# A change to a kernel

A Trainium2 kernel in raw Bass. Each change is traced through the code before it is run; then its result is given, and at the end why.

## The inputs

From the reference program:

~~~python
D_MODEL = 1024
BATCH = 1
SEQ = 256
DEPTH = 2
N_MIXERS = 2
N_A_LAYERS = (DEPTH + 1) // 2
N_B_LAYERS = DEPTH // 2
GLA_HEADS = 4
GLA_DK = (D_MODEL // 2) // GLA_HEADS
GLA_DV = D_MODEL // GLA_HEADS
GLA_GATE_RANK = 16
GLA_GATE_NORM = 16.0
GLA_CHUNK = 64
GLA_QK = GLA_HEADS * GLA_DK
GLA_V = GLA_HEADS * GLA_DV
GLA_IN = 2 * GLA_QK + 2 * GLA_V + 2 * GLA_GATE_RANK
DIFF_HEADS = 8
DIFF_DH = D_MODEL // DIFF_HEADS // 2
DIFF_QK = DIFF_HEADS * 2 * DIFF_DH
DIFF_V = DIFF_HEADS * 2 * DIFF_DH
DIFF_IN = 2 * DIFF_QK + DIFF_V
Q_BLOCK = 128
REL_BUCKETS = 32
REL_MAX_DIST = 128
D_FF = 2816
EPS = 1e-6
DEPTH_2 = 4
N_MIXERS_2 = 3
N_POOL_LAYERS = (DEPTH_2 + 2) // 3
N_GDN_LAYERS = (DEPTH_2 + 1) // 3
N_MLA_LAYERS = DEPTH_2 // 3
POOL_WIDTH = 2 * D_MODEL
POOL_WINDOWS = (2, 4, 8, 16)
POOL_GROUP = POOL_WIDTH // len(POOL_WINDOWS)
GDN_HEADS = 8
GDN_DK = 128
GDN_DV = 256
GDN_CONV = 4
GDN_CHUNK = 64
GDN_QK = GDN_HEADS * GDN_DK
GDN_V = GDN_HEADS * GDN_DV
MLA_HEADS = 16
def setup_inputs(seed=0):
    out = dict(first_inputs(seed))
    for name, value in second_inputs(seed + 1).items():
        if name != "x":
            out[name + "_2"] = value
    return out
def setup_inputs(seed=0):
    import zlib
    import numpy as np
    out = dict(_drawn_inputs(seed))
    spreads = {}
    factors = {'gla_o_norm_g': 3.422,
     'diff_qk_norm_g': 3.425,
     'diff_subln_g': 5.339,
     'norm_g_2': 2.902,
     'pool_scale_2': 5.687,
     'gdn_norm_g_2': 7.823,
     'mla_q_norm_g_2': 8.0,
     'mla_kv_norm_g_2': 8.0,
     'final_g_2': 2.797}
    for name, (base, spread) in spreads.items():
        noise = np.random.default_rng([zlib.crc32(name.encode()), seed]).standard_normal(out[name].shape)
        drawn = base * np.exp(spread * noise) if base else spread * noise
        out[name] = __import__('jax').numpy.asarray(drawn.astype(out[name].dtype))
    for name, factor in factors.items():
        out[name] = (out[name] * factor).astype(out[name].dtype)
    return out
~~~

## The kernel

This version passes the check below. Parts that the changes do not touch are left out, as marked.

~~~python
from contextlib import ExitStack, contextmanager
import numpy as np
import concourse.bass as bass
from concourse import mybir
F32 = mybir.dt.float32
F32R = mybir.dt.float32r
U32 = mybir.dt.uint32
I32 = mybir.dt.int32
ALU = mybir.AluOpType
ACT = mybir.ActivationFunctionType
AX_X = mybir.AxisListType.X
P = 128
SEQ = 256
TT = SEQ // P
DM = 1024
KD = DM // P
DFF = 2816
KF = DFF // P
BANK = 512
EPS = 1e-6
SLOTS = 4
SLOT = 1024
GLA_H, GLA_DK, GLA_DV, GLA_RANK = 4, 128, 256, 16
GLA_QK, GLA_V = GLA_H * GLA_DK, GLA_H * GLA_DV
GLA_NORM = 16.0
# ... lines 26 to 29 left out
DIFF_H, DIFF_DH = 8, 64
DIFF_AHEAD = 4
REL_BUCKETS, REL_MAX_DIST = 32, 128
# ... lines 33 to 36 left out
GDN_H, GDN_DK, GDN_DV, GDN_CONV = 8, 128, 256, 4
GDN_QK, GDN_V = GDN_H * GDN_DK, GDN_H * GDN_DV
MLA_H, MLA_NOPE, MLA_ROPE, MLA_DV = 16, 128, 64, 128
# ... lines 40 to 45 left out
def shape_constants():
# ... lines 47 to 52 left out
    for n in range(LEVELS):
        s = 1 << n
        block, second = p // (2 * s), (p // s) % 2
# ... lines 56 to 59 left out
    after = (p[:, None] > p[None, :]).astype(np.float32)
# ... lines 61 to 73 left out
    half = MLA_ROPE // 2
# ... lines 75 to 77 left out
    both = pairs.sum(axis=2)
    near = np.concatenate([both[:P // 2, :, :P // 2], both[P // 2:, :, P // 2:]], axis=0)[:, :LEVELS - 1]
    parts = dict(ident=np.eye(P, dtype=np.float32), pool=heads, gla=near.reshape(P, -1), gdn=gdn, diff=hot, mla=mla)
# ... lines 81 to 84 left out
    return np.ascontiguousarray(np.concatenate(list(parts.values()), axis=1), dtype=np.float32), at
ROWS = dict(norm=0, norm2=48, scale=80, bgate=112, gla_o=120, gdn_o=122, subln=124, qk=125, conv=128, mla_q=256, mla_kv=262)
GAINS = 266
VECS = 12
HEAD = 3
ARENA = 20480
class Count:
    def __init__(self, sem, n=0):
        self.sem, self.n, self.more = sem, n, 0
    def up(self, ins, k=1):
        ins.then_inc(self.sem, k)
        self.n += k
    def wait(self, eng, back=0):
        eng.wait_ge(self.sem, self.n + self.more - back)
    def take(self, eng, k=1):
        self.n += k
        self.wait(eng)
@contextmanager
def rounds(eng, times, counts):
    start = {c: c.n for c in counts}
    with eng.Fori(0, times) as i:
        for c, per in counts.items():
            c.more = i * per
        yield i
        for c, per in counts.items():
            assert c.n - start[c] == per, (c.sem, c.n - start[c], per)
            c.n, c.more = start[c] + times * per, 0
class At:
    def __init__(self, value, like):
        self.value, self.like = value, like
def number(i):
    return i.value if isinstance(i, At) else i
def like(i):
# ... lines 118 to 124 stand in the diff
        self.n = len(self.chunks)
        self.end = [max(p for p in range(self.n) if self.chunks[p][0] == n) + 1 for n in range(len(parts))]
    def pieces(self, i, p):
        n, k, nk, w = self.chunks[p]
        return self.parts[n][3](number(i), k, nk)
    def chunk(self, i, p):
        return self.chunk0 + number(i) * self.n + p
    def half(self, n):
        return (n, 0) if self.times > 1 else (0, n)
    def odd(self, i, part=0):
        return (self.block0 + like(i) * len(self.parts) + part) % 2
    def evacuated(self, i, part=0):
        return 2 + self.evac0 + number(i) * len(self.parts) + part + 1
class Plan:
    def __init__(self, gemms):
        self.order, self.chunk_at, self.loads, self.block_at = gemms, [], [], []
        block, loads = 0, [0] * SLOTS
        evac = {"dve_evac": 0, "act_evac": 0}
        before = None
        pooled = 0
        for g in gemms:
# ... lines 146 to 156 left out
            before = g
        self.named = {g.name: g for g in gemms}
    def slot(self, g, i, p):
        return (g.chunk0 + like(i) * g.n + p) % SLOTS
# ... lines 161 to 165 left out
def linear(name, w, kt, cols, times, per, first=0, evac="dve_evac"):
    def source(i, k, nk):
        ap = w[k * P:(k + nk) * P, bass.ds(i * cols + first, cols)].rearrange("(t k) n -> k t n", k=P)
        return [(lambda s: s[:, 0:nk * cols].rearrange("p (t n) -> p t n", t=nk), ap)]
    return Gemm(name, times, [(kt, cols, per, source)], evac)
# ... lines 171 to 177 left out
def gate_up(name, w):
    half = BANK // 2
    pair = w.rearrange("k (two f) -> k two f", two=2)
    def source(i, k, nk):
        view = lambda s, n: s.rearrange("p (t h f) -> p t h f", t=2, h=2)[:, 0:nk, n, :]
        return [(lambda s, n=n: view(s, n), pair[k * P:(k + nk) * P, n, bass.ds(i * half, half)].rearrange("(t k) f -> k t f", k=P))
                for n in range(2)]
# ... lines 185 to 192 stand in the diff
    return [linear(f"{st}.u", t["pool_w_in_2"][n], KD, BANK, blocks, 2),
            linear(f"{st}.gate", t["pool_w_in_2"][n], KD, BANK, blocks, 2, first=POOL_W, evac="act_evac"),
            *[linear(f"{st}.grp{g}", t["pool_w_grp_2"][n, g], POOL_W // len(POOL_WINDOWS) // P, BANK, 1, 2)
              for g in range(len(POOL_WINDOWS))],
            linear(f"{st}.out", t["pool_w_out_2"][n], POOL_W // P, BANK, TT, 2)]
# ... lines 198 to 231 left out
def build(nc, t, out, stages):
    konst, at = t["consts"], shape_constants()[1]
    ctx = ExitStack()
    with ctx:
        def sb(name, cols, dt=F32, parts=P):
            return ctx.enter_context(nc.sbuf_tensor(name, [parts, cols], dt))
        def sem(name):
            return ctx.enter_context(nc.semaphore(name))
# ... lines 240 to 246 stand in the diff
        ident = sb("ident", P)
        gains = sb("gains", GAINS)
        stage_const = sb("stage_const", 2048)
        stat = sb("stat", 96)
        rstd = sb("rstd", TT)
        eps = sb("eps", 1)
        one = sb("one", 1)
        warm = sb("warm", 1)
        arena = sb("arena", ARENA)
        def tiles(sizes, first=0, limit=ARENA - TT * DM):
            made = {}
            for name, cols in sizes.items():
                made[name] = arena[:, first:first + cols]
                first += cols
            assert first <= limit, first
            return made
        acc = ctx.enter_context(nc.psum_tensor("acc", [P, 4 * BANK], F32))
        tp = ctx.enter_context(nc.psum_tensor("tp", [P, 2 * BANK], F32))
        mx = ctx.enter_context(nc.psum_tensor("mx", [P, 2 * BANK], F32))
        raw_loaded = [sem(f"raw_loaded{s}") for s in range(SLOTS)]
# ... lines 267 to 270 left out
        S = Sems()
# ... lines 272 to 277 left out
        for st in stages:
            gemms += PRODUCTS[st.rstrip("0123")](t, st)
        plan = Plan(gemms)
        G = plan.named
        def slot(tile, g, i, p, off=0, n=SLOT):
            first = plan.slot(g, i, p) * SLOT + off
            return tile[:, first:first + n]
# ... lines 285 to 290 stand in the diff
            if g.pooled:
                eng.wait_ge(S["pool_split"], g.pool0 + g.chunk(i, p) - g.chunk0 + 1)
            else:
                eng.wait_ge(S["split"], SLOTS + g.chunk(i, p) - g.pool0 + 1)
        def wait_used(eng, g, i, p):
            eng.wait_ge(S["chunk_used"], SLOTS + g.chunk(i, p) + 1)
        def wait_block(eng, g, i, part=0):
            wait_used(eng, g, i, g.end[part] - 1)
        def wait_evacuated(eng, g, i, part=0, back=0):
            eng.wait_ge(S[g.evac], g.evacuated(i, part) - back)
        class Feed:
            def __init__(self, chunk):
                self.chunk, self.at = chunk, 0
            def to(self, c):
                for n in range(self.at, min(c, len(plan.chunk_at))):
                    self.chunk(*plan.chunk_at[n])
                self.at = max(self.at, min(c, len(plan.chunk_at)))
            def before_evac(self, g, i, part=0, ahead=HEAD):
                self.to(g.chunk(i, g.end[part]) + ahead)
# ... lines 310 to 319 left out
        for n, st in enumerate(("pool0", "gdn", "mla", "pool1")):
            norm_gain[st] = ROWS["norm2"] + n * KD
        first_product = {st: next(g for g in gemms if g.name.split(".")[0] == st) for st in stages}
        following = dict(zip(stages, stages[1:]))
        with_consts = [st for st in stages if not st.startswith("ffn")]
# ... lines 325 to 334 stand in the diff
        def pool_view(name, first=0, n=SEQ):
            return pool_t[name].rearrange("p (c t) -> p c t", c=4)[:, :, POOL_PAD + first:POOL_PAD + first + n]
        gla_t = tiles(dict(qk=2 * TT * BANK, row=SEQ, wide=TT * 2 * GLA_RANK, kq=2 * GLA_H * SEQ,
                           v=TT * GLA_V, silu=TT * GLA_V, z=2 * GLA_H * SEQ, la=2 * GLA_H * SEQ,
                           cum=2 * GLA_H * SEQ, st=TT * GLA_H * SEQ, near=TT * GLA_H * P // 2))
        gla_t["w2"], gla_t["lrt"] = gla_t["silu"][:, 0:2 * GLA_QK], gla_t["silu"][:, 2 * GLA_QK:2 * GLA_QK + SEQ]
        diff_t = tiles(dict(qk=2 * TT * BANK, bias=TT * DIFF_H * SEQ, qt=DIFF_H * SEQ, kz=2 * DIFF_H * SEQ, v=TT * DM,
# ... lines 342 to 363 left out
        last = 2 * qkv_blocks - 4
# ... lines 365 to 404 left out
        bias_stage = stages[stages.index("diff") - 1] if "diff" in stages else None
# ... lines 406 to 427 left out
        block = ctx.enter_context(nc.Block())
        @block.sync
        def _(sp):
            see = Seen()
            sp.dma_start(ident[:, :], konst[:, at["ident"][0]:at["ident"][0] + P]).then_inc(S["ident_loaded"], 16)
            def load_chunk(g, i, p):
                if isinstance(i, At):
                    wait_split(sp, g, At(i.value - SLOTS // g.n, i.like - SLOTS // g.n), p)
                elif g.chunk(i, p) >= SLOTS:
                    wait_split(sp, *plan.chunk_at[g.chunk(i, p) - SLOTS])
                for view, ap in g.pieces(i, p):
                    sp.dma_start(view(slot(w_raw, g, i, p)), ap).then_inc(raw_loaded[plan.slot(g, i, p)], 16)
# ... lines 440 to 468 left out
        def _(pool):
            see = Seen()
            def vec(row, count, ap, c0=0, cols=P):
# ... lines 472 to 491 left out
            def stage_free(st):
                g = first_product[st].before
                if g is not None:
                    wait_evacuated(pool, g, g.times - 1)
            def consts(st, name, free=None):
# ... lines 497 to 499 left out
                else:
                    wait_evacuated(pool, free, free.times - 1)
                pool.dma_start(stage_const[:, 0:cols], konst[:, c0:c0 + cols]).then_inc(S["const_loaded"], 16)
# ... lines 503 to 509 left out
            def diff():
# ... lines 511 to 513 left out
                for dst, src in small:
                    pool.dma_start(dst, src).then_inc(S["diff_small_loaded"], 16)
                see["diff_vec_ready"].take(pool)
                pool.dma_start(bias_vec, diff_t["vec"][0:DIFF_H, :]).then_inc(S["diff_vec_stored"], 16)
# ... lines 518 to 526 left out
            def gdn():
                consts("gdn", "gdn")
                for dst, src in (("a_log", "gdn_a_log_2"), ("dt", "gdn_dt_bias_2")):
                    pool.dma_start(gdn_t[dst], t[src].to_broadcast([P, GDN_H])).then_inc(S["gdn_small_loaded"], 16)
                pool.wait_ge(S["const_loaded"], const_count["gdn"])
# ... lines 532 to 548 left out
            def mla():
# ... lines 550 to 557 left out
                def rope(src, dst):
# ... lines 559 to 561 left out
                    pool.tensor_tensor(dst[:, :, :, 0:half], tmp[:, 0], tmp[:, 1], ALU.subtract).then_inc(S["pool_step"], 1)
# ... lines 563 to 591 left out
        def _(pe):
            see = Seen()
            pe.sem_inc(S["chunk_used"], SLOTS)
            pe.wait_ge(S["ident_loaded"], 16)
            for _ in range(4):
                pe.matmul(mx[:, BANK:BANK + P], ident[:, :], ident[:, :], start=True, stop=True)
            pe.wait_ge(S["norm_rows_loaded"], 16)
# ... lines 599 to 607 stand in the diff
                u = see["tp_ready"].n % 2
                for src, col in pairs:
                    last = pe.transpose(bank(tp, u, col, P), src, ident[:, :])
                see["tp_ready"].up(last)
                see["tp_free"].n += 1
# ... lines 613 to 617 left out
            def wait_bank(g, i, part):
                n = like(i) * len(g.parts) + part
                if n < 2 and not isinstance(i, At):
                    if g.block0 + n >= 2:
                        wait_evacuated(pe, *plan.block_at[g.block0 + n - 2])
                else:
                    wait_evacuated(pe, g, i, part, back=2)
            def product(g, i, xt, part=0, k0=0, need=None, between=None, only=None):
                if only is None or only == min(p for p in range(g.n) if g.chunks[p][0] == part):
                    wait_bank(g, i, part)
                kt, w = g.parts[part][0:2]
                for p, (n, k, nk, _) in enumerate(g.chunks):
                    if n != part or only not in (None, p):
                        continue
                    pe.wait_ge(S["rounded"], g.chunk(i, p) + 1)
                    x_of = {}
                    for kk in range(nk):
                        if need is not None and kk % 2 == 0:
                            need(k + kk)
                        hi, lo, tile = xt(k + kk) if callable(xt) else (*xt, k0 + k + kk)
                        b_hi = slot(w_hi, g, i, p, kk * w, w)
                        for t in (hi, lo):
                            for tok in range(TT):
                                x_of[kk, tok] = hi[:, tile * SEQ + tok * P:tile * SEQ + (tok + 1) * P]
                                pe.matmul(acc_of(g, i, part, tok, 0, w), t[:, tile * SEQ + tok * P:tile * SEQ + (tok + 1) * P], b_hi,
                                          start=t is hi and k + kk == 0, stop=False)
                    wait_split(pe, g, i, p)
                    for kk in range(nk):
                        for tok in range(TT):
                            last = pe.matmul(acc_of(g, i, part, tok, 0, w), x_of[kk, tok], slot(w_lo, g, i, p, kk * w, w),
                                             start=False, stop=k + kk == kt - 1)
                    last.then_inc(S["chunk_used"], 1)
                    if between is not None:
                        between(p)
            def product_t(g, i, need=None, between=None):
# ... lines 653 to 655 left out
                for p, (_, k, nk, _) in enumerate(g.chunks):
                    pe.wait_ge(S["rounded"], g.chunk(i, p) + 1)
# ... lines 658 to 669 left out
                    last.then_inc(S["chunk_used"], 1)
                    if between is not None:
                        between(p)
            def narrow(g, need=None):
                wait_bank(g, 0, 0)
                pe.wait_ge(S["rounded"], g.chunk(0, 0) + 1)
# ... lines 676 to 685 left out
                last.then_inc(S["chunk_used"], 1)
            def turn_narrow(g, src):
                wait_evacuated(pe, g, 0)
                w = g.parts[0][1]
                see["tp_free"].wait(pe, back=1)
# ... lines 691 to 704 left out
            def norm(st):
                late = (1, 2) if first_product[st].n > 1 else ()
                turn_x(st, [u for u in range(KD // 2) if (st, u) not in norm_units and u - 1 not in late])
                def need(k):
                    u = k // 2
                    if u in late:
                        turn_x(st, [u + 1])
                    turned(norm_units[st, u])
                return need
            def finish(g, xt, need=None, between=None, first=0):
                st = following.get(g.name.split(".")[0])
                for p in range(first, g.n):
                    product(g, 0, xt, need=need, between=between, only=p)
                product(g, 1, xt, between=lambda p: turn_x(st, (0, 1)) if p == 1 and st else None)
# ... lines 719 to 722 left out
                product(g, 0, xt, part=1, only=g.n - 2, need=need)
                if st:
                    turn_x(st, (0, 1))
                product(g, 0, xt, part=1, only=g.n - 1, need=need)
            def last_of(u0):
# ... lines 728 to 756 stand in the diff
                y = pool_t["y"]
                def row(p):
                    if p == 2:
                        see["pool_wide_ready"].take(pe)
                        for tok in range(TT):
# ... lines 762 to 780 left out
            def gla():
                need = norm("gla")
                lr_g, q_g, k_g, v0_g, g_g, v1_g, out_g = (G[f"gla.{n}"] for n in ("lr", "q", "k", "v0", "g", "v1", "out"))
                lrt, w2, qk, kq, v, st, wide = (gla_t[n] for n in ("lrt", "w2", "qk", "kq", "v", "st", "wide"))
                narrow(lr_g, need)
                def row():
# ... lines 787 to 791 left out
                def gates_of(j):
# ... lines 793 to 796 left out
                    if d == 1:
                        see["tp_free"].wait(pe, back=1)
# ... lines 799 to 814 left out
                def turn_qk(i, hp):
# ... lines 816 to 818 left out
                    if j < 2:
                        see["tp_free"].wait(pe, back=1)
# ... lines 821 to 911 left out
                u0 = see["tp_ready"].n
# ... lines 913 to 924 left out
            def diff():
# ... lines 926 to 996 left out
            def gdn():
# ... lines 998 to 1006 left out
                def after_conv(u):
# ... lines 1008 to 1010 left out
                    if u < 2 * qk_blocks:
                        kind, h0 = u // qk_blocks, u % qk_blocks * 2
# ... lines 1013 to 1157 left out
                u0 = see["tp_ready"].n
# ... lines 1159 to 1286 left out
        def _(act):
            see = Seen()
            act.sem_inc(S["act_evac"], 2)
            act.dma_start(rows[0:norm_rows, 0:P], t["norm_g"].rearrange("a b (k p) -> (a b k) p", p=P)).then_inc(S["norm_rows_loaded"], 16)
            step = see["act_step"]
            def round_chunk(g, i, p):
                n = g.chunks[p][2] * g.chunks[p][3]
                act.wait_ge(raw_loaded[plan.slot(g, i, p)], plan.loaded(g, i, p))
                act.wait_ge(S["chunk_used"], g.chunk(i, p) + 1)
                act.activation(slot(w_hi, g, i, p, 0, n), slot(w_raw, g, i, p, 0, n), ACT.Copy).then_inc(S["rounded"], 1)
            feed = Feed(round_chunk)
            def hi_part(dst, k, gain=None):
                see["tp_ready"].take(act)
                u = (see["tp_ready"].n - 1) % 2
                hi = dst[0]
                if gain is None:
                    last = act.activation(hi[:, bass.ds(k * SEQ, BANK)], bank(tp, u), ACT.Copy)
                else:
                    for c in range(2):
                        last = act.activation(hi[:, (k + c) * SEQ:(k + c + 1) * SEQ], bank(tp, u, c * SEQ, SEQ), ACT.Copy,
                                              scale=gains[:, gain(k + c):gain(k + c) + 1])
                see["turned_hi"].up(last)
# ... lines 1309 to 1323 left out
            def norm(st):
                if first_product[st].before is None:
                    see["gains_ready"].take(act)
                    for u in range(KD // 2):
                        norm_part(st, [u])
                        feed.to(u + 1)
                    squares(st)
                    return
                g = first_product[st]
                if st not in begun:
                    norm_part(st, (0, 1))
                if g.n == 1:
                    act.activation(warm[:, :], eps[:, :], ACT.Sqrt)
                    norm_part(st, (2, 3))
                    feed.to(g.chunk0 + SLOTS)
                    squares(st)
                    return
                feed.to(g.chunk0 + SLOTS)
                squares(st)
                norm_part(st, (2,))
                feed.to(g.chunk0 + SLOTS + 1)
                norm_part(st, (3,))
            def finish(g):
                feed.before_evac(g, 0)
                st = following.get(g.name.split(".")[0])
                if st:
                    feed.to(g.chunk(1, 0) + SLOTS + 1)
                    norm_part(st, (0, 1))
                    begun.add(st)
                if g is gemms[-1]:
                    feed.to(g.chunk(1, 0) + SLOTS + 1)
                    wait_evacuated(act, g, 0)
                    half_squares(0)
                    act.activation(warm[:, :], eps[:, :], ACT.Sqrt)
                feed.before_evac(g, 1)
# ... lines 1359 to 1370 left out
            def last_norm():
# ... lines 1372 to 1378 left out
                see["stat_ready"].up(last)
                see["rstd_ready"].take(act)
                for tok in range(TT):
                    see["out_ready0"].up(act.activation(last_t["out"][:, tok * DM:tok * DM + BANK], last_t["xg"][:, tok * BANK:(tok + 1) * BANK],
                                                        ACT.Copy, scale=rstd[:, tok:tok + 1]))
# ... lines 1384 to 1416 stand in the diff
            def scaled_evac(g, i, dst, width, func, first=0):
                wait_block(act, g, i)
                w = g.parts[0][1]
                for tok in range(TT):
# ... lines 1421 to 1452 left out
            def gla():
# ... lines 1454 to 1502 left out
                down, up = -1.0 / GLA_NORM, 1.0 / GLA_NORM
# ... lines 1504 to 1528 left out
                def quadrants(n):
                    s_n = 1 << n
                    for tok in range(TT):
                        act.wait_ge(S["gla_s_ready"], TT * (n + 1) + tok + 1)
                        for b in range(P // (2 * s_n)):
                            for a in range(2):
                                rows, into = 2 * s_n * b + s_n * a, 2 * s_n * b + s_n * (1 - a)
# ... lines 1536 to 1622 left out
            def diff():
# ... lines 1624 to 1693 left out
            def gdn():
# ... lines 1695 to 1744 left out
                def silu(u):
                    cols = slice(u % 2 * BANK, (u % 2 + 1) * BANK)
                    act.wait_ge(S["tp_free"], 2 + tapped[u])
                    see["gdn_conv_done"].up(act.activation(conv[:, cols], conv[:, cols], ACT.Silu))
# ... lines 1749 to 1818 left out
                for i in range(1, blocks):
# ... lines 1820 to 1823 left out
                    if i < blocks - 1:
                        def between():
                            feed.before_evac(qkv_g, i, ahead=SLOTS)
                            if i == blocks - 2:
                                evac_late(i)
# ... lines 1829 to 1950 left out
        def _(dve):
# ... lines 1952 to 1954 left out
            dve.sem_inc(S["tp_free"], 2)
            step = see["dve_step"]
            dve.memset(eps[:, :], EPS).then_inc(S["init_done"], 1)
            dve.memset(one[:, :], 1.0).then_inc(S["init_done"], 1)
            see["rows_turned"].take(dve)
            see["gains_ready"].up(dve.tensor_copy(gains[:, 0:norm_rows], mx[:, 0:norm_rows]))
            see["gains_ready"].wait(dve)
            def low_chunk(g, i, p):
# ... lines 1963 to 1965 left out
                dve.wait_ge(S["rounded"], g.chunk(i, p) + 1)
                dve.tensor_tensor(slot(w_lo, g, i, p, 0, n), slot(w_raw, g, i, p, 0, n),
                                  slot(w_hi, g, i, p, 0, n).bitcast(F32), ALU.subtract).then_inc(S["split"], 1)
# ... lines 1969 to 1971 left out
            def lo_part(dst, k, gain=None):
                see["turned_hi"].take(dve)
                see["tp_ready"].n += 1
                u = unit()
                hi, lo = dst
                if gain is None:
                    last = dve.tensor_tensor(lo[:, bass.ds(k * SEQ, BANK)], bank(tp, u), hi[:, bass.ds(k * SEQ, BANK)].bitcast(F32),
                                             ALU.subtract)
                else:
                    for c in range(2):
                        cols = slice((k + c) * SEQ, (k + c + 1) * SEQ)
                        last = dve.scalar_tensor_tensor(out=lo[:, cols], in0=bank(tp, u, c * SEQ, SEQ),
                                                        scalar=gains[:, gain(k + c):gain(k + c) + 1],
                                                        in1=hi[:, cols].bitcast(F32), op0=ALU.mult, op1=ALU.subtract)
                see["tp_free"].up(last)
            def plain_part(dst):
                see["tp_ready"].take(dve)
                see["tp_free"].up(dve.tensor_copy(dst, bank(tp, unit())))
# ... lines 1990 to 1996 left out
            def norm(st):
                if first_product[st].before is None:
                    for u in range(KD // 2):
                        norm_part(st, [u])
                        feed.to(u + 1)
                    rms()
                    return
                g = first_product[st]
                if st not in begun:
                    norm_part(st, (0, 1))
                if g.n == 1:
                    norm_part(st, (2, 3))
                    feed.to(g.chunk0 + SLOTS)
                else:
                    feed.to(g.chunk0 + SLOTS)
                    norm_part(st, (2,))
                    feed.to(g.chunk0 + SLOTS + 1)
                    norm_part(st, (3,))
                rms()
# ... lines 2016 to 2048 left out
            def narrow_evac(g, dst):
                wait_block(dve, g, 0)
                w = g.parts[0][1]
                dve.tensor_copy(dst[0:w, :], acc_of(g, 0, 0, 0, 0, SEQ)[0:w, :]).then_inc(S["dve_evac"], 1)
            def take_narrow(g, dst):
                see["tp_ready"].take(dve)
                w = g.parts[0][1]
                for tok in range(TT):
                    last = dve.tensor_scalar(dst[:, tok * w:(tok + 1) * w], bank(tp, unit(), tok * w, w), rstd[:, tok:tok + 1], None, ALU.mult)
                    if tok == 0:
                        step.up(last)
                see["tp_free"].up(last)
                see["tp_free"].wait(dve)
# ... lines 2062 to 2095 stand in the diff
                norm(st)
                see["rstd_ready"].wait(dve)
                for tok in range(TT):
                    last = dve.tensor_scalar(pool_t["wide"][:, tok * P:(tok + 1) * P], one[:, 0:1].to_broadcast([P, P]),
                                             rstd[:, tok:tok + 1], None, ALU.mult)
# ... lines 2101 to 2103 left out
                def evac_t(i):
                    wait_block(dve, u_g, i)
                    row = pool_t["row"].rearrange("p (a t) -> p a t", a=1).to_broadcast([P, 2, SEQ])
# ... lines 2107 to 2129 left out
                for i in range(u_g.times):
                    feed.before_evac(u_g, i)
                    if i == 0:
                        dve.wait_ge(S["const_loaded"], const_count[st])
# ... lines 2134 to 2146 left out
                for n in range(len(POOL_WINDOWS)):
# ... lines 2148 to 2150 left out
                    if n == 0:
                        wait_evacuated(dve, gate, gate.times - 1)
# ... lines 2153 to 2160 left out
            def gla():
                lr_g, q_g, k_g, v0_g, g_g, v1_g, out_g = (G[f"gla.{n}"] for n in ("lr", "q", "k", "v0", "g", "v1", "out"))
                z, la, cum, kq, wide = (gla_t[n] for n in ("z", "la", "cum", "kq", "wide"))
# ... lines 2164 to 2172 left out
                dve.tensor_tensor(gla_t["lrt"][0:2 * GLA_RANK, :], acc_of(lr_g, 0, 0, 0, 0, SEQ)[0:2 * GLA_RANK, :],
                                  gla_t["row"][0:2 * GLA_RANK, :], ALU.mult).then_inc(S["dve_evac"], 1)
# ... lines 2175 to 2195 left out
                def sums(d):
                    see["gla_log_ready"].wait(dve, back=1 - d)
# ... lines 2198 to 2252 left out
                dve.sem_inc(S["tp_free"], 4)
# ... lines 2254 to 2310 left out
            def diff():
# ... lines 2312 to 2322 left out
                for m in range(2):
                    rows = slice(m * DIFF_DH, (m + 1) * DIFF_DH)
# ... lines 2325 to 2420 left out
            def gdn():
# ... lines 2422 to 2445 left out
                def convolve(u):
                    see["turned_hi"].take(dve)
                    see["tp_ready"].n += 1
                    for k in range(GDN_CONV - 2, -1, -1):
                        back = GDN_CONV - 1 - k
# ... lines 2451 to 2479 left out
                    dve.sem_inc(S["tp_free"], 1)
# ... lines 2481 to 2516 left out
                            see["tp_free"].up(dve.tensor_copy(gdn_square(part(name, q), 0, 1), src))
# ... lines 2518 to 2545 left out
                    see["tp_free"].up(dve.tensor_tensor(heads(gdn_t["k0"][:, half * BANK:(half + 1) * BANK]), heads(bank(tp, unit())), r,
                                                        ALU.mult))
# ... lines 2548 to 2613 left out
                def gated(h):
                    if h % 2 == 0:
                        wait_evacuated(dve, gate_g, h // 2)
                    for tok, o in enumerate((values(0, h), o1[:, h * GDN_DV:(h + 1) * GDN_DV])):
                        n = tok * GDN_H + h
                        c0 = tok * BANK + h % 2 * GDN_DV
                        silu = gdn_early_gate(h // 2)[:, c0:c0 + GDN_DV] if h < 4 else gates(tok, h)
# ... lines 2621 to 2637 left out
            def mla():
# ... lines 2639 to 2684 left out
                for i in range(gate_g.times):
# ... lines 2686 to 2689 left out
                    if i == 2:
                        see["tp_ready"].take(dve)
                        for h in range(2):
                            rows = slice(h * MLA_ROPE, (h + 1) * MLA_ROPE)
# ... lines 2694 to 2702 left out
                    see["tp_free"].up(dve.tensor_copy(mla_t["qr"], bank(tp, unit(), 0, SEQ)))
# ... lines 2704 to 2707 left out
                        see["tp_free"].up(dve.tensor_copy(mla_t["pt"][:, h * 3 * P:(h + 1) * 3 * P], bank(tp, unit(), 0, 3 * P)))
# ... lines 2709 to 2777 left out
~~~

## The check

Each version is built for the chip and then run in the instruction-level simulator with its race detector on. The run must end, and the outputs must be finite and agree with the reference within bounds. A version can fail by a data race, a semaphore race, a deadlock, NaN or inf, wrong values, a read of memory that it has not written, or a refusal by the build. The simulator fills memory that was never written with NaN and refuses most reads of bytes that still belong to an earlier tile.

## Change 1, to the kernel above

~~~diff
--- before.py
+++ after.py
@@ -118,7 +118,7 @@
     return i.like if isinstance(i, At) else i
 class Gemm:
     def __init__(self, name, times, parts, evac="dve_evac", turn_by=None):
-        self.name, self.times, self.parts, self.evac = name, times, parts, evac
+        self.name, self.times, self.parts, self.evac, self.in_mx = name, times, parts, evac, False
         self.chunks = [(n, k, min(per, kt - k), w) for n, (kt, w, per, _) in enumerate(parts) for k in range(0, kt, per)]
         if turn_by is not None:
             self.chunks.sort(key=lambda c: (c[1] // turn_by, c[0], c[1]))
@@ -185,8 +185,9 @@
     return Gemm(name, DFF // half, [(KD, BANK, 2, source)])
 def ffn_products(t, st):
     n = int(st[-1])
-    return [gate_up(f"{st}.up", t["ffn_w_gu"][n // 2, n % 2]),
-            linear(f"{st}.down", t["ffn_w_down"][n // 2, n % 2], KF, BANK, TT, 2)]
+    down = linear(f"{st}.down", t["ffn_w_down"][n // 2, n % 2], KF, BANK, TT, 2)
+    down.in_mx = True
+    return [gate_up(f"{st}.up", t["ffn_w_gu"][n // 2, n % 2]), down]
 def pool_products(t, st):
     n = int(st[-1])
     blocks = POOL_W // BANK
@@ -240,7 +241,8 @@
         w_raw = sb("w_raw", SLOTS * SLOT)
         w_hi = sb("w_hi", SLOTS * SLOT, F32R)
         w_lo = sb("w_lo", SLOTS * SLOT, F32R)
-        norm_hi, norm_lo = sb("norm_hi", KD * SEQ, F32R), sb("norm_lo", KD * SEQ, F32R)
+        norm_both = sb("norm_both", 2 * KD * SEQ, F32R)
+        norm_hi, norm_lo = norm_both[:, 0:KD * SEQ], norm_both[:, KD * SEQ:2 * KD * SEQ]
         inner_hi, inner_lo = sb("inner_hi", KF * SEQ, F32R), sb("inner_lo", KF * SEQ, F32R)
         norm_t, inner_t = (norm_hi, norm_lo), (inner_hi, inner_lo)
         x = sb("x", TT * DM)
@@ -285,6 +287,8 @@
         def bank(base, index, off=0, n=BANK):
             return base[:, index * BANK + off:index * BANK + off + n]
         def acc_of(g, i, part, tok, off=0, n=BANK):
+            if g.in_mx and number(i) == 0:
+                return bank(mx, tok, off, n)
             b = (g.odd(i, part) * 2 + tok) * BANK + off
             return acc[:, b:b + n]
         def wait_split(eng, g, i, p):
@@ -325,10 +329,16 @@
         const_count = {st: 16 * (n + 1) for n, st in enumerate(with_consts)}
         UP = DFF // (BANK // 2)
         LOOPED = (UP - 3) // 2 * 2
+        assert LOOPED + 2 < UP
         junk = arena[:, ARENA - TT * DM:]
         rows = arena[:, ARENA - TT * DM - 3 * P:ARENA - TT * DM]
         norm_rows = ROWS["norm2"]
-        ffn_t = tiles(dict(silu=2 * BANK, act=2 * BANK))
+        ffn_t = tiles(dict(gate=BANK, act=2 * BANK, wide=TT * P, row=SEQ))
+        def ffn_pair(i, kind):
+            tile = acc[:, kind * 2 * BANK:(kind + 1) * 2 * BANK] if like(i) % 2 == 0 else (mx, tp)[kind][:, :]
+            return tile.rearrange("p (c a t) -> p a c t", c=2, a=2)
+        def ffn_act(i):
+            return ffn_t["act"][:, like(i) % 2 * BANK:(like(i) % 2 + 1) * BANK]
         pool_t = tiles(dict(u=POOL_T, even=POOL_T, odd=POOL_T, p=4 * SEQ, wide=TT * P, row=SEQ, y=TT * POOL_W))
         pool_first = sum(a.shape[1] for a in pool_t.values())
         last_t = tiles(dict(g=DM, xg=TT * BANK, out=TT * DM), first=pool_first)
@@ -599,9 +609,8 @@
             see["rows_turned"].up(pe.transpose(mx[:, 0:norm_rows], rows[0:norm_rows, 0:P], ident[0:norm_rows, 0:norm_rows]))
             def turn_rows():
                 pe.wait_ge(S["vec_loaded"], 16 * VECS)
-                pe.wait_ge(S["gains_ready"], 1)
                 for n, count in enumerate((P, P, GAINS - 2 * P)):
-                    last = pe.transpose(mx[:, n * P:n * P + count], rows[0:count, n * P:(n + 1) * P], ident[0:count, 0:count])
+                    last = pe.transpose(bank(mx, 1, n * P, count), rows[0:count, n * P:(n + 1) * P], ident[0:count, 0:count])
                 see["rows_turned"].up(last)
             def turn(pairs):
                 see["tp_free"].wait(pe, back=1)
@@ -728,29 +737,63 @@
                 return lambda k: turned(u0 + k // 2)
             def ffn(st):
                 up, down = G[f"{st}.up"], G[f"{st}.down"]
-                need = norm(st)
-                act = ffn_t["act"]
-                u0 = see["tp_ready"].n
-                def turn_act(i):
-                    wait_evacuated(pe, up, i)
-                    half = up.odd(i) * BANK
-                    turn([(act[:, half + tok * SEQ + c * P:half + tok * SEQ + (c + 1) * P], c * SEQ + tok * P) for c in range(2) for tok in range(TT)])
-                product(up, 0, norm_t, need=need)
+                need_x = norm(st)
+                lo_before = see["ffn_lo_ready"].n
+                see["ffn_lo_ready"].n += UP
+                def block(i, need=None, between=None):
+                    tile = lambda c: ffn_pair(i, c // 2)[:, :, c % 2, :]
+                    for p, (_, k, nk, _) in enumerate(up.chunks):
+                        pe.wait_ge(S["rounded"], up.chunk(i, p) + 1)
+                        for kk in range(nk):
+                            if need is not None and kk % 2 == 0:
+                                need(k + kk)
+                            both = norm_both[:, :].rearrange("p (a n) -> p a n", a=2)[:, :, (k + kk) * SEQ:(k + kk + 1) * SEQ]
+                            for c in range(BANK // P):
+                                pe.matmul(tile(c), slot(w_hi, up, i, p, kk * BANK + c * P, P), both, start=k + kk == 0, stop=False,
+                                          skip_group_check=True)
+                        wait_split(pe, up, i, p)
+                        for kk in range(nk):
+                            for c in range(BANK // P):
+                                last = pe.matmul(tile(c)[:, 0, :], slot(w_lo, up, i, p, kk * BANK + c * P, P),
+                                                 norm_hi[:, (k + kk) * SEQ:(k + kk + 1) * SEQ], start=False, stop=k + kk == KD - 1,
+                                                 skip_group_check=True)
+                        last.then_inc(S["chunk_used"], 1)
+                        if between is not None:
+                            between(p)
+                def rows_under(p):
+                    if p == 1:
+                        see["ffn_wide_ready"].take(pe)
+                        for tok in range(TT):
+                            last = pe.matmul(bank(mx, 0, tok * P, P), ffn_t["wide"][:, tok * P:(tok + 1) * P], ident[:, :], start=True, stop=True)
+                        see["ffn_row_sum"].up(last)
+                        if st == bias_stage:
+                            pe.wait_ge(S["const_loaded"], const_count["diff"])
+                            pe.wait_ge(S["diff_small_loaded"], 32)
+                            see["diff_vec_sum"].up(pe.matmul(bank(mx, 1)[0:DIFF_H, :], diff_t["table"][0:REL_BUCKETS, :],
+                                                             stage_const[0:REL_BUCKETS, 0:2 * SEQ], start=True, stop=True))
+                    if p == 2 and first_product[st].before is None:
+                        turn_rows()
+                for n in (1, 2):
+                    if up.block0 >= n:
+                        wait_evacuated(pe, *plan.block_at[up.block0 - n])
+                block(0, need_x, rows_under)
+                see["ffn_row_ready"].take(pe)
                 if first_product[st].before is None:
-                    turn_rows()
+                    pe.wait_ge(S["gains_ready"], 2)
                 if st == bias_stage:
-                    pe.wait_ge(S["const_loaded"], const_count["diff"])
-                    pe.wait_ge(S["diff_small_loaded"], 32)
-                    see["diff_vec_sum"].up(pe.matmul(mx[0:DIFF_H, 0:2 * SEQ], diff_t["table"][0:REL_BUCKETS, :],
-                                                     stage_const[0:REL_BUCKETS, 0:2 * SEQ], start=True, stop=True))
-                with rounds(pe, LOOPED // 2, {see["tp_ready"]: 2, see["tp_free"]: 2}) as r:
+                    pe.wait_ge(S["diff_vec_ready"], 1)
+                block(1)
+                with rounds(pe, LOOPED // 2, {}) as r:
                     for n in range(2):
-                        product(up, At(2 * r + n + 1, n + 1), norm_t)
-                        turn_act(At(2 * r + n, n))
-                for i in range(LOOPED + 1, UP):
-                    product(up, i, norm_t)
-                    turn_act(i - 1)
-                finish(down, inner_t, need=last_of(u0), between=lambda p: turn_act(UP - 1) if p == 0 else None)
+                        i = At(2 * r + n + 2, n + 2)
+                        wait_evacuated(pe, up, i, back=2)
+                        block(i)
+                for i in range(LOOPED + 2, UP):
+                    wait_evacuated(pe, up, i, back=2)
+                    block(i)
+                def need_act(k):
+                    pe.wait_ge(S["ffn_lo_ready"], lo_before + k // 2 + 1)
+                finish(down, inner_t, need=need_act)
             def pool_mixer(st):
                 need = norm(st)
                 u_g, gate = G[f"{st}.u"], G[f"{st}.gate"]
@@ -1384,33 +1427,45 @@
             def ffn(st):
                 up, down = G[f"{st}.up"], G[f"{st}.down"]
                 norm(st)
-                silu = ffn_t["silu"]
-                def gate(i):
+                def copy_half(i):
                     wait_block(act, up, i)
-                    wait_evacuated(act, up, i, back=2)
-                    half = up.odd(i) * BANK
-                    for tok in range(TT):
-                        last = act.activation(silu[:, half + tok * SEQ:half + (tok + 1) * SEQ], acc_of(up, i, 0, tok, 0, SEQ), ACT.Silu,
-                                              scale=rstd[:, tok:tok + 1])
-                    see["sg_ready"].up(last)
-                feed.before_evac(up, 0)
+                    act.activation(ffn_t["gate"].rearrange("p (c t) -> p c t", c=2), ffn_pair(i, 0)[:, 1], ACT.Copy)
+                    see["ffn_half_ready"].up(act.activation(ffn_act(i).rearrange("p (c t) -> p c t", c=2), ffn_pair(i, 1)[:, 1], ACT.Copy))
+                def silu(i):
+                    see["ffn_gate_ready"].take(act)
+                    see["ffn_silu_ready"].up(act.activation(ffn_t["gate"], ffn_t["gate"], ACT.Silu))
+                def hi_act(i):
+                    see["ffn_act_ready"].take(act)
+                    see["ffn_hi_ready"].up(act.activation(inner_hi[:, bass.ds(2 * number(i) * SEQ, BANK)], ffn_act(i), ACT.Copy))
                 see["rstd_ready"].take(act)
-                gate(0)
+                feed.to(up.chunk(0, 2) + SLOTS)
+                see["ffn_row_sum"].take(act)
+                see["ffn_row_ready"].up(act.activation(ffn_t["row"], bank(mx, 0, 0, SEQ), ACT.Copy))
                 if st == bias_stage:
                     see["diff_vec_sum"].take(act)
-                    see["diff_vec_ready"].up(act.activation(diff_t["vec"][0:DIFF_H, :], mx[0:DIFF_H, 0:2 * SEQ], ACT.Copy))
-                with rounds(act, LOOPED // 2, {see["tp_ready"]: 2, see["turned_hi"]: 2, see["sg_ready"]: 2}) as r:
+                    see["diff_vec_ready"].up(act.activation(diff_t["vec"][0:DIFF_H, :], bank(mx, 1)[0:DIFF_H, :], ACT.Copy))
+                feed.before_evac(up, 0)
+                copy_half(0)
+                silu(0)
+                feed.before_evac(up, 1)
+                hi_act(0)
+                copy_half(1)
+                silu(1)
+                counts = ("ffn_half_ready", "ffn_gate_ready", "ffn_silu_ready", "ffn_act_ready", "ffn_hi_ready")
+                with rounds(act, LOOPED // 2, {see[c]: 2 for c in counts}) as r:
                     for n in range(2):
-                        i = At(2 * r + n + 1, n + 1)
+                        i = At(2 * r + n + 2, n + 2)
                         feed.looped(up, i)
-                        gate(i)
-                        hi_part(inner_t, 2 * (2 * r + n))
+                        hi_act(At(2 * r + n + 1, n + 1))
+                        copy_half(i)
+                        silu(i)
                 feed.skip(up, LOOPED)
-                for i in range(LOOPED + 1, UP):
+                for i in range(LOOPED + 2, UP):
                     feed.before_evac(up, i)
-                    gate(i)
-                    hi_part(inner_t, 2 * (i - 1))
-                hi_part(inner_t, 2 * (UP - 1))
+                    hi_act(i - 1)
+                    copy_half(i)
+                    silu(i)
+                hi_act(UP - 1)
                 if first_product[st].before is None:
                     see["gains_ready"].take(act)
                 finish(down)
@@ -2062,34 +2117,54 @@
             def ffn(st):
                 up, down = G[f"{st}.up"], G[f"{st}.down"]
                 norm(st)
-                silu, act_t = ffn_t["silu"], ffn_t["act"]
+                gate = ffn_t["gate"].rearrange("p (c t) -> p c t", c=2)
+                row = ffn_t["row"].rearrange("p (c t) -> p c t", c=1).to_broadcast([P, 2, SEQ])
                 def times_up(i):
-                    see["sg_ready"].take(dve)
-                    half = up.odd(i) * BANK
-                    for tok in range(TT):
-                        at_tok = slice(half + tok * SEQ, half + (tok + 1) * SEQ)
-                        last = dve.scalar_tensor_tensor(out=act_t[:, at_tok], in0=acc_of(up, i, 0, tok, SEQ, SEQ),
-                                                        scalar=rstd[:, tok:tok + 1], in1=silu[:, at_tok], op0=ALU.mult, op1=ALU.mult)
+                    see["ffn_half_ready"].take(dve)
+                    act_i = ffn_act(i).rearrange("p (c t) -> p c t", c=2)
+                    step.up(dve.tensor_tensor(gate, ffn_pair(i, 0)[:, 0], gate, ALU.add))
+                    last = dve.tensor_tensor(act_i, ffn_pair(i, 1)[:, 0], act_i, ALU.add)
                     last.then_inc(S["dve_evac"], 1)
-                feed.before_evac(up, 0)
+                    step.wait(dve)
+                    see["ffn_gate_ready"].up(dve.tensor_tensor(gate, gate, row, ALU.mult))
+                    wait_evacuated(dve, up, i)
+                    step.up(dve.tensor_tensor(act_i, act_i, row, ALU.mult))
+                    see["ffn_silu_ready"].take(dve)
+                    step.wait(dve)
+                    see["ffn_act_ready"].up(dve.tensor_tensor(ffn_act(i), ffn_t["gate"], ffn_act(i), ALU.mult))
+                def lo_act(i):
+                    see["ffn_hi_ready"].take(dve)
+                    at_i = bass.ds(2 * number(i) * SEQ, BANK)
+                    see["ffn_lo_ready"].up(dve.tensor_tensor(inner_lo[:, at_i], ffn_act(i), inner_hi[:, at_i].bitcast(F32), ALU.subtract))
                 see["rstd_ready"].wait(dve)
-                times_up(0)
+                for tok in range(TT):
+                    last = dve.tensor_scalar(ffn_t["wide"][:, tok * P:(tok + 1) * P], one[:, 0:1].to_broadcast([P, P]),
+                                             rstd[:, tok:tok + 1], None, ALU.mult)
+                see["ffn_wide_ready"].up(last)
+                feed.to(up.chunk(0, 2) + SLOTS)
                 if first_product[st].before is None:
                     see["rows_turned"].take(dve)
-                    see["gains_ready"].up(dve.tensor_copy(gains[:, norm_rows:GAINS], mx[:, norm_rows:GAINS]))
+                    see["gains_ready"].up(dve.tensor_copy(gains[:, norm_rows:GAINS], bank(mx, 1, norm_rows, GAINS - norm_rows)))
                     see["gains_ready"].wait(dve)
-                with rounds(dve, LOOPED // 2, {see["tp_free"]: 2, see["tp_ready"]: 2, see["turned_hi"]: 2, see["sg_ready"]: 2}) as r:
+                feed.before_evac(up, 0)
+                see["ffn_row_ready"].take(dve)
+                times_up(0)
+                feed.before_evac(up, 1)
+                lo_act(0)
+                times_up(1)
+                counts = ("dve_step", "ffn_half_ready", "ffn_gate_ready", "ffn_silu_ready", "ffn_act_ready", "ffn_hi_ready", "ffn_lo_ready")
+                with rounds(dve, LOOPED // 2, {see[c]: 4 if c == "dve_step" else 2 for c in counts}) as r:
                     for n in range(2):
-                        i = At(2 * r + n + 1, n + 1)
+                        i = At(2 * r + n + 2, n + 2)
                         feed.looped(up, i)
+                        lo_act(At(2 * r + n + 1, n + 1))
                         times_up(i)
-                        lo_part(inner_t, 2 * (2 * r + n))
                 feed.skip(up, LOOPED)
-                for i in range(LOOPED + 1, UP):
+                for i in range(LOOPED + 2, UP):
                     feed.before_evac(up, i)
+                    lo_act(i - 1)
                     times_up(i)
-                    lo_part(inner_t, 2 * (i - 1))
-                lo_part(inner_t, 2 * (UP - 1))
+                lo_act(UP - 1)
                 residual(down, 0.5)
             def pool_mixer(st):
                 u_g, gate = G[f"{st}.u"], G[f"{st}.gate"]
~~~

### Trace

1. The hunks in order.
- Gemm gains `in_mx`, and `ffn_products` sets it on down.
- `norm_hi` and `norm_lo` become halves of `norm_both`.
- `acc_of` sends down block 0 to `mx`.
- `ffn_t` becomes gate, act, wide and row. `ffn_pair` puts even up blocks in acc banks 0-3 and odd ones in mx plus tp.
- `turn_rows` writes mx bank 1 and drops its wait for `gains_ready` 1.
- The PE ffn uses `block`, with up blocks produced already transposed. `rows_under` runs between chunks: p==1 takes `ffn_wide_ready` and writes mx bank 0 (and bank 1 for the bias stage), and p==2 calls `turn_rows`.
- The ACT ffn uses `copy_half`, `silu` and `hi_act`. The DVE ffn uses `times_up`, `lo_act`, and a `wide` write after `norm`.

2. Shapes in `block`. `ffn_pair` splits 1024 columns into c=2, a=2, t=256. `tile(c)` is `[:, :, c % 2, :]`, so its 2 x 256 columns are one whole 2 KiB bank. The moving operand `both` is [128, 2, 256], 512 columns in all. The Trainium skill's PSUM page limits an output to one bank, and this meets it exactly. The weight offset `kk * BANK + c * P` puts the gate in c=0,1 and up in c=2,3, as the `(t h f)` layout does.

3. Do start flags clear a neighbour? `start=k + kk == 0` occurs once per bank, and that matmul writes all 512 columns. The `w_lo` matmul then adds to `tile(c)[:, 0, :]` with start False. Each group owns its bank, so no clear reaches another group's sum.

4. Loop counts. UP = 2816/256 = 11 and LOOPED = (11-3)//2*2 = 8. Blocks 0 and 1 are peeled, 2..9 are looped, and 10 is the tail. The assert is 10 < 11. The DVE `step` rises twice per block, 4 per round of two, which matches the dictionary. The five ACT counters and the other DVE counters move once per block, 2 per round.

5. Block 1 overwrites mx and tp. mx bank 0 is last read by ACT's row copy, and PE takes `ffn_row_ready`. Bank 1 is read by the gains copy or the diff_vec copy, covered by `gains_ready` 2 and `diff_vec_ready` 1. For tp, block 0 needs the low parts of x, produced by the `lo_part` that raises `tp_free`. The body of `turned` is left out, so that wait is not confirmed by a printed line.

6. Down block 0 sits in mx. `wait_bank` waits for `block_at[block0 - 2]`, which is up block 9, the last odd block. Its evacuation increment comes from DVE's second add, and that follows `ffn_half_ready`, after ACT's reads. Down block 1 waits for up block 10 before writing acc. Both reuses are closed by those waits.

7. `turn_rows` without its wait: bank 1 was previously touched only by PE warm-up matmuls, while the first gains copy reads `mx[:, 0:norm_rows]`, 48 columns of bank 0. Bank 0 is rewritten only after `ffn_wide_ready`, which DVE raises after its `gains_ready` wait. The removed wait is not missed.

8. Can the new `ffn_wide_ready` wait at p==1 be met? The up gemm has KD=8 and per=2, so its chunks are k=0, 2, 4, 6 for p=0..3. As n=4 > 1, PE `norm` sets `late = (1, 2)`. Its initial `turn_x` excludes every u with `u - 1` in late, so units 2 and 3 are not transposed there. `need` issues them: `if u in late: turn_x(st, [u + 1])`.

9. PE by hand for the first ffn stage. Units 0 and 1 are turned up front. Chunk 0 calls need(0), u=0, with no turn. Chunk 1 calls need(2), u=1, and turns unit 2. Then `between(1)` runs `rows_under(1)` and reaches `see["ffn_wide_ready"].take(pe)`. Unit 3 would be turned by need(4), u=2, inside chunk 2, which comes later in PE's instruction stream.

10. DVE by hand. `ffn` calls `norm(st)` before anything else. At the first stage this loops `norm_part(st, [u])` for u=0..3 and only then calls `rms()`. The `wide` write stands after `norm(st)` and after `see["rstd_ready"].wait(dve)`. ACT is the same: it runs `norm_part(st, [u])` for all four before `squares(st)`. The bodies of `norm_part` are left out, but the printed helpers `hi_part` and `lo_part` take `tp_ready` and `turned_hi`, counts that rise only when PE has transposed the unit.

11. Is there another source of unit 3? `finish` of a preceding stage turns only `(0, 1)`, and the first stage has no predecessor. No printed PE line before chunk 2 turns unit 3. The cycle is therefore: PE after chunk 1 waits for DVE's `wide`; DVE waits for unit 3's high part; ACT waits for unit 3's transpose; PE issues that transpose only in chunk 2.

12. Does a later stage escape? There `norm` on DVE runs `norm_part(st, (2,))`, `norm_part(st, (3,))` and `rms()`. Unit 3 is again ahead of rstd, so the same cycle holds. The pool mixer's comparable hook is `if p == 2:` with `pool_wide_ready`. There chunk 2 has already run need(4) and turned unit 3, so that hook does not form the cycle.

13. Could feed progress break it? Chunks 0..2 are rounded without needing PE past chunk 1. None of that supplies a transpose. Nothing in the cycle depends on timing.

14. Remaining places, briefly. `times_up` waits `step` before multiplying gate, and it waits for its own evacuation count before multiplying act. `silu` and `hi_act` each take a DVE count. `copy_half(i)` overwrites gate only after `hi_act(i-1)` took `ffn_act_ready`, which follows the last read of gate. No earlier failure shows there.

15. Weighing. The cycle of steps 9-11 is met in the first block of an ffn stage on every schedule. The unseen `norm_part` bodies are the one reservation, and both printed part helpers demand the transpose. The forecast is a deadlock: PE stops at `ffn_wide_ready` after chunk 1 while DVE and ACT wait for the transpose of unit 3.

Verdict before the run: it deadlocks (chance of passing: 4 in 100).

### Result

The version deadlocked.

~~~text
DeadlockException: Deadlock detected!
simulate(): machine quiescent with 24 timeline(s) still parked — deadlock:
  core 0 I-11810: parked on SemWait { wait: SyncWait { sync_type: semaphore, id: 141, ant_name: Some("tp_ready"), wait_mode: sem_ge_imm, wait_value: Some(4), wait_reg: None }, receive_overhead_ns: 8 }
  core 0 I-1343: parked on SemWait { wait: SyncWait { sync_type: semaphore, id: 117, ant_name: Some("dve_evac"), wait_mode: sem_ge_imm, wait_value: Some(15), wait_reg: None }, receive_overhead_ns: 8 }
  core 0 I-14806: parked on SemWait { wait: SyncWait { sync_type: semaphore, id: 205, ant_name: Some("turned_hi"), wait_mode: sem_ge_imm, wait_value: Some(4), wait_reg: None }, receive_overhead_ns: 7 }
[cut]
~~~

## Trying a fix

Steps 8 to 11 found it. The wait for `tp_ready` at 4 is unit 3's transpose in the first ffn stage, and `turned_hi` at 4 its high part; the parked `dve_evac` 15 is 2 + 11 + 2, that stage's last block. The repair here is to issue unit 3 before `ffn_wide_ready` is taken.

~~~diff
--- before.py
+++ after.py
@@ -762,5 +762,5 @@
                             between(p)
                 def rows_under(p):
-                    if p == 1:
+                    if p == 2:
                         see["ffn_wide_ready"].take(pe)
                         for tok in range(TT):
~~~

By chunk 2's end `need(4)` has issued unit 3, so `wide` no longer depends on a later PE instruction. The feeds ahead of `ffn_row_sum` reach chunk 5 of the stage, which needs only chunks 0 and 1 used, so they add no cycle. `turn_rows` now follows in the same hook but writes the other mx bank. The rest of the rewrite has not run beyond this point; a left-out feed or stage body could still hide a second fault. Chance of passing: 82 in 100.

The patched version passed the check.

The run confirms that the order of transposes and `ffn_wide_ready` was the fault; the patched version was not run on a chip. The patch cures it: unit 3 is issued before PE takes the count. It adds no wait and keeps the whole change. It only moves the row sum, and the bias matmul in its stage, from before chunk 2 to after it in PE's stream.

## Why change 1 failed

A wait in an in-order instruction stream cannot depend on work that the same stream issues later. The code's wait order decides the case, and the Trainium skill's debugging page names an unsatisfiable set of semaphore waits as a hang cause. Before the change PE's up block 0 waited for nothing made from the stage's `rstd`; ACT and DVE applied it per token as they read `acc`. Later up blocks did wait for evacuations made with it, but all four transposes had been issued by then. A chip would hang as well, since PE's instruction stream never reaches the transpose; not run.

The trace in hindsight. The forecast was right, and steps 8 to 11 decided it. Steps 5 and 10 rested partly on left-out bodies, `turned` and `norm_part`, and said so; the deadlock message settles step 10's reservation in the first stage. Step 12 rested on the left-out middle of the pool stage without saying so when it compared the pool hook. The pass of the patched version supports steps 3 to 7 and 14 in the simulator only. The trace named no second fault, and the run showed none.

To carry over. When a callback between chunks of a matmul waits for another engine's result, list the work that the same PE stream issues only after that wait, here a transpose in a later chunk, and check that the producer of that result needs none of it, directly or through a third engine.
